# Reordering the last block-sum step and the opening of the d=2 gate product sequence

A Trainium2 kernel in Tile, reviewed for correctness before it was run.

## The reference

~~~python
import jax, jax.numpy as jnp
from jax import lax
import numpy as np
D_MODEL = 1024
BATCH = 1
SEQ = 1024
DEPTH = 1
CHUNK = 128
GM_GROUPS = 8
GM_WIDTH = 512
GM_GROUP_DIM = GM_WIDTH // GM_GROUPS
N_HEADS = 8
N_KV_HEADS = 2
HEAD_DIM = 64
Q_PER_KV = N_HEADS // N_KV_HEADS
Q_WIDTH = N_HEADS * HEAD_DIM
KV_WIDTH = N_KV_HEADS * HEAD_DIM
WINDOW = 128
BLOCK = 128
N_BRANCH = 2
D_FF = ((-(-8 * D_MODEL // 3) + 255) // 256) * 256
IN_WIDTH = 2 * GM_WIDTH + Q_WIDTH + 2 * KV_WIDTH + N_BRANCH * D_MODEL
N_MOD = 6
EPS = 1e-6
NEG_INF = -1e30
kernel_name = "hybrid_gmlp_swa_alibi_adaln_encoder"
def rmsnorm(x, gain):
    xf = x.astype(jnp.float32)
    y = xf * lax.rsqrt(jnp.mean(xf * xf, axis=-1, keepdims=True) + EPS)
    return (y * gain.astype(jnp.float32)).astype(x.dtype)
def alibi_slopes():
    h = jnp.arange(1, N_HEADS + 1, dtype=jnp.float32)
    return jnp.exp2(-8.0 * h / N_HEADS)
def gmlp_branch(u, v, v_gain, w_s, b_s):
    b, s, _ = u.shape
    u = jax.nn.gelu(u)
    v = rmsnorm(jax.nn.gelu(v), v_gain)
    v = v.reshape(b, s // CHUNK, CHUNK, GM_GROUPS, GM_GROUP_DIM)
    mixed = jnp.einsum('gts,bnsgc->bntgc', w_s, v) + b_s.T[None, None, :, :, None]
    return u * mixed.reshape(b, s, GM_WIDTH)
def window_attention_branch(q, k, v, q_gain, k_gain, sink):
    b, s, _ = q.shape
    nb = s // BLOCK
    q = rmsnorm(q.reshape(b, s, N_HEADS, HEAD_DIM), q_gain)
    k = rmsnorm(k.reshape(b, s, N_KV_HEADS, HEAD_DIM), k_gain)
    v = v.reshape(b, s, N_KV_HEADS, HEAD_DIM)
    qb = q.reshape(b, nb, BLOCK, N_KV_HEADS, Q_PER_KV, HEAD_DIM)
    def band(t):
        tp = jnp.pad(t, ((0, 0), (BLOCK, BLOCK), (0, 0), (0, 0)))
        tp = tp.reshape(b, nb + 2, BLOCK, N_KV_HEADS, HEAD_DIM)
        return jnp.concatenate([tp[:, :-2], tp[:, 1:-1], tp[:, 2:]], axis=2)
    kb, vb = band(k), band(v)
    logits = jnp.einsum('bnqkgd,bnskd->bnkgqs', qb, kb).astype(jnp.float32) * (HEAD_DIM ** -0.5)
    qi = jnp.arange(BLOCK)[:, None]
    kj = jnp.arange(3 * BLOCK)[None, :]
    dist = jnp.abs(kj - BLOCK - qi)
    kpos = jnp.arange(nb)[:, None] * BLOCK - BLOCK + jnp.arange(3 * BLOCK)[None, :]
    valid = (dist <= WINDOW)[None] & ((kpos >= 0) & (kpos < s))[:, None, :]
    slopes = alibi_slopes().reshape(N_KV_HEADS, Q_PER_KV)
    bias = -slopes[:, :, None, None] * dist.astype(jnp.float32)[None, None]
    logits = jnp.where(valid[None, :, None, None], logits + bias[None, None], NEG_INF)
    sink_logit = jnp.broadcast_to(
        sink.astype(jnp.float32).reshape(1, 1, N_KV_HEADS, Q_PER_KV, 1, 1),
        logits.shape[:-1] + (1,))
    probs = jax.nn.softmax(jnp.concatenate([logits, sink_logit], axis=-1), axis=-1)[..., :-1]
    out = jnp.einsum('bnkgqs,bnskd->bnqkgd', probs.astype(vb.dtype), vb)
    return out.reshape(b, s, Q_WIDTH)
def hybrid_layer(x, c, w_ada, b_ada, norm1_g, w_in, gm_v_g, gm_w_s, gm_b_s,
                 q_norm_g, k_norm_g, attn_sink, w_a, w_b, w_o, norm2_g,
                 w_ffn_in, w_ffn_out):
    mod = jax.nn.silu(c) @ w_ada + b_ada
    sh1, sc1, gt1, sh2, sc2, gt2 = jnp.split(mod[:, None, :], N_MOD, axis=-1)
    h = rmsnorm(x, norm1_g) * (1.0 + sc1) + sh1
    z = h @ w_in
    cuts = np.cumsum([GM_WIDTH, GM_WIDTH, Q_WIDTH, KV_WIDTH, KV_WIDTH, D_MODEL]).tolist()
    u, v, q, k, va, gate_a, gate_b = jnp.split(z, cuts, axis=-1)
    a_out = gmlp_branch(u, v, gm_v_g, gm_w_s, gm_b_s) @ w_a
    b_out = window_attention_branch(q, k, va, q_norm_g, k_norm_g, attn_sink) @ w_b
    merged = jax.nn.sigmoid(gate_a) * a_out + jax.nn.sigmoid(gate_b) * b_out
    x = x + gt1 * (merged @ w_o)
    h2 = rmsnorm(x, norm2_g) * (1.0 + sc2) + sh2
    f_gate, f_up = jnp.split(h2 @ w_ffn_in, 2, axis=-1)
    x = x + gt2 * ((jax.nn.silu(f_gate) * f_up) @ w_ffn_out)
    return x
def setup_inputs(seed: int = 0) -> dict:
    key = jax.random.key(seed)
    ks = jax.random.split(key, 20)
    f32 = jnp.float32
    def nrm(k, shape, scale):
        return jax.random.normal(k, shape, f32) * scale
    def gain(k, shape):
        return 1.0 + 0.02 * jax.random.normal(k, shape, f32)
    L, D = DEPTH, D_MODEL
    return {
        "x": nrm(ks[0], (BATCH, SEQ, D), 1.0),
        "c": nrm(ks[1], (BATCH, D), 1.0),
        "w_ada": nrm(ks[2], (L, D, N_MOD * D), 0.5 * D ** -0.5),
        "b_ada": nrm(ks[3], (L, N_MOD * D), 0.02),
        "norm1_g": gain(ks[4], (L, D)),
        "w_in": nrm(ks[5], (L, D, IN_WIDTH), D ** -0.5),
        "gm_v_g": gain(ks[6], (L, GM_WIDTH)),
        "gm_w_s": nrm(ks[7], (L, GM_GROUPS, CHUNK, CHUNK), CHUNK ** -0.5),
        "gm_b_s": gain(ks[8], (L, GM_GROUPS, CHUNK)),
        "q_norm_g": gain(ks[9], (L, HEAD_DIM)),
        "k_norm_g": gain(ks[10], (L, HEAD_DIM)),
        "attn_sink": nrm(ks[11], (L, N_HEADS), 0.5),
        "w_a": nrm(ks[12], (L, GM_WIDTH, D), GM_WIDTH ** -0.5),
        "w_b": nrm(ks[13], (L, Q_WIDTH, D), Q_WIDTH ** -0.5),
        "w_o": nrm(ks[14], (L, D, D), D ** -0.5),
        "norm2_g": gain(ks[15], (L, D)),
        "w_ffn_in": nrm(ks[16], (L, D, 2 * D_FF), D ** -0.5),
        "w_ffn_out": nrm(ks[17], (L, D_FF, D), D_FF ** -0.5),
    }
def reference(x, c, w_ada, b_ada, norm1_g, w_in, gm_v_g, gm_w_s, gm_b_s,
              q_norm_g, k_norm_g, attn_sink, w_a, w_b, w_o, norm2_g,
              w_ffn_in, w_ffn_out):
    for l in range(DEPTH):
        x = hybrid_layer(x, c, w_ada[l], b_ada[l], norm1_g[l], w_in[l], gm_v_g[l],
                         gm_w_s[l], gm_b_s[l], q_norm_g[l], k_norm_g[l], attn_sink[l],
                         w_a[l], w_b[l], w_o[l], norm2_g[l], w_ffn_in[l], w_ffn_out[l])
    return x
_drawn_inputs = setup_inputs
def setup_inputs(seed=0):
    import zlib
    import numpy as np
    out = dict(_drawn_inputs(seed))
    spreads = {}
    factors = {'b_ada': 2.792,
     'norm1_g': 8.0,
     'gm_v_g': 8.0,
     'gm_b_s': 8.0,
     'q_norm_g': 8.0,
     'k_norm_g': 8.0,
     'attn_sink': 8.0,
     'norm2_g': 8.0}
    for name, (base, spread) in spreads.items():
        noise = np.random.default_rng([zlib.crc32(name.encode()), seed]).standard_normal(out[name].shape)
        drawn = base * np.exp(spread * noise) if base else spread * noise
        out[name] = __import__('jax').numpy.asarray(drawn.astype(out[name].dtype))
    for name, factor in factors.items():
        out[name] = (out[name] * factor).astype(out[name].dtype)
    return out
~~~

## The kernel before

This version deadlocked:

~~~text
DeadlockException: Deadlock detected!
Tile wh_857_4163 (needed by I-4165, InstTensorCopy from kernel.py::66) is waiting for a slot of tag 'wh' of pool 'wpool' (bufs=3); all of that tag's slots are held by wh_840_4072, wh_842_4076, wh_849_4128.
Tile hs_878_4298 (needed by I-4300, InstDMACopy from kernel.py::111) is waiting for a slot of tag 'hs' of pool 't2' (bufs=2); all of that tag's slots are held by hs_855_4159, hs_856_4160.
If the tiles on a line above must be live at the same time, raise bufs= for their tag or give some of them another tag.
  line 1682, in kernel: with _tile.TileContext(nc) as tc:
~~~

Parts that the change does not touch are left out, as marked.

~~~python
from contextlib import ExitStack
import concourse.bass as bass
import concourse.tile as tile
from concourse import mybir
from concourse.masks import make_identity
from concourse._compat import with_exitstack
F32 = mybir.dt.float32
F32R = mybir.dt.float32r
BF16 = mybir.dt.bfloat16
AF = mybir.ActivationFunctionType
ALU = mybir.AluOpType
AX = mybir.AxisListType
PSUM = bass.MemoryType.PSUM
P = 128
D = 1024
S = 1024
KT = D // P
HALF = 512
NT = HALF // P
NB = S // P
GW = 512
GROUPS = 8
HD = 64
NH = 8
NKV = 2
QPK = NH // NKV
DFF = 2816
NF = DFF // P
EPS = 1e-6
NEG = -1e30
UNIT = 1024
FA, FB, FC = 2, 1, 4
# ... lines 33 to 56 left out
):
# ... lines 58 to 70 left out
    V, A, G, T = (Engine(e) for e in (nc.vector, nc.scalar, nc.gpsimd, nc.tensor))
    pool = lambda name, bufs=1, **kw: tc.tile_pool(name=name, bufs=bufs, **kw)
# ... lines 73 to 75 left out
    mid = ctx.enter_context(pool("mid", 8))
    t2 = ctx.enter_context(pool("t2", 4))
    small = ctx.enter_context(pool("small", 4))
    dram = ctx.enter_context(tc.tile_pool(name="dram", bufs=1, space=bass.MemoryType.DRAM))
# ... lines 80 to 86 left out
    def mm_bank():
        return psum.tile([P, 512], F32, tag="mm", name=nm("mm"))
    def at_bank():
        return psum.tile([P, 512], F32, tag="at", name=nm("at"))
    def tmp(dt=F32):
        return t2.tile([P, 512], dt, tag="t2", name=nm("t2"))
    def stream(tag):
        return t2.tile([P, 512], F32, tag=tag, name=nm(tag), bufs=2)
    def midt(dt, shape):
        return mid.tile([P, 2048], dt, tag="mid", name=nm("mid")).rearrange(
            "p (a b) -> p a b", a=shape
        )
    def hid():
        return hpool.tile([P, 2048], F32R, tag="h", name=nm("h")).rearrange(
# ... lines 101 to 103 left out
    def jt(dt, shape):
        return jpools[0].tile([P, 2048], dt, tag="j", name=nm("j")).rearrange(
            "p (a b) -> p a b", a=shape
        )
    def sm(n, name):
        return small.tile([P, n], F32, tag=name, name=nm(name))
# ... lines 110 to 113 left out
    def after(ins, prev):
        if prev is not None:
            tc.add_manual_dep(
# ... lines 117 to 120 left out
    def raw_unit(src):
        r = wpool.tile([P, UNIT], F32, tag="raw", name=nm("raw"))
        load(r, src)
        return r
    def unit(src, eng=None, raw=None):
        r = raw if raw is not None else raw_unit(src)
        h = wpool.tile([P, UNIT], F32R, tag="wh", name=nm("wh"))
        l = wpool.tile([P, UNIT], F32R, tag="wl", name=nm("wl"))
# ... lines 129 to 135 left out
    ident = const.tile([P, P], F32, tag="ident", name="ident")
    make_identity(nc, ident)
    identr = const.tile([P, P], F32R, tag="identr", name="identr")
    V.tensor_copy(identr, ident)
    ones = const.tile([P, P], F32, tag="ones", name="ones")
    V.memset(ones, 1.0)
    zeros = const.tile([P, P], F32R, tag="zeros", name="zeros")
    V.tensor_scalar(zeros, ones, 0.0, None, op0=ALU.mult)
    nhalf = const.tile([P, 16], F32, tag="nhalf", name="nhalf")
    V.memset(nhalf, -0.5)
    epsc = const.tile([P, 1], F32, tag="epsc", name="epsc")
    V.memset(epsc, EPS)
    cc = const.tile([P, 72], F32, tag="cc", name="cc")
    bada, g1c, g2c, bsT = cc[:, :48], cc[:, 48:56], cc[:, 56:64], cc[:, 64:72]
    badap = const.tile([P, 48], F32, tag="badap", name="badap")
    def load_cond():
        crow = wpool.tile([P, UNIT], F32, tag="raw", name="crow")[0:1, :]
# ... lines 153 to 163 left out
    mod = const.tile([P, 48], F32, tag="mod", name="mod")
    acc_mod = const.tile([P, 48], F32, tag="acc_mod", name="acc_mod")
    SH1, SC1, GT1, SH2, SC2, GT2 = (8 * i for i in range(6))
    def ada_dot(r, col):
        V.scalar_tensor_tensor(
# ... lines 169 to 171 left out
    def ada_end(col, gain=None):
        o = mod[:, col : col + 1]
        if gain is None:
            V.tensor_scalar(o, acc_mod[:, col : col + 1], bada[:, col : col + 1],
# ... lines 176 to 185 left out
    x1d = dram.tile([D, S], F32, tag="x1d", name="x1d")
    NP = NF // 2
    wS = dram.tile([NP, P, 4 * HALF], F32, tag="wS", name="wS")
    tA = dram.tile([NP, P, 4 * HALF], F32, tag="tA", name="tA")
    tB = dram.tile([NP, P, 4 * HALF], F32, tag="tB", name="tB")
    rows_d = lambda n, name, w=HALF: dram.tile([n, P, w], F32, tag=name, name=name)
# ... lines 192 to 196 left out
    silu_c = cpool.tile([P, D], F32, tag="c", name="silu_c")
    rows = apool.tile([P, GW + 2 * HD + NH], F32, tag="rows", name="rows")
    vgain, gq, gk = rows[:, :GW], rows[:, GW : GW + HD], rows[:, GW + HD : GW + 2 * HD]
    sinkb = rows[:, GW + 2 * HD :]
    gqk = apool.tile([P, HD], F32, tag="gqk", name="gqk")
    nsink = apool.tile([P, NH], F32, tag="nsink", name="nsink")
    bias = apool.tile([P, NH, 384], BF16, tag="bias", name="bias")
# ... lines 204 to 222 left out
    kbuf = apool.tile([P, 2, NKV, 5 * P], F32R, tag="kbuf", name="kbuf")
# ... lines 224 to 240 left out
    def ss_tile():
        return small.tile([P, 640], F32, tag="ss", name=nm("ss"), bufs=1)
    rcol = [const.tile([P, 5], F32, tag=f"rcol{i}", name=f"rcol{i}") for i in range(4)]
# ... lines 244 to 250 left out
    def modulate(src, rb, k, sc, sh, hH, hL, dst):
        shift = mod[:, sh + k : sh + k + 1]
        V.scalar_tensor_tensor(out=dst, in0=src, scalar=mod[:, sc + k : sc + k + 1], in1=rb,
                               op0=ALU.mult, op1=ALU.mult)
        A.activation(hH, dst, AF.Identity, bias=shift)
# ... lines 256 to 276 left out
    def v_tile(ps):
        vt = attp.tile([P, 2, P], F32R, tag="vt", name=nm("vt"), bufs=5)
# ... lines 279 to 312 left out
    def q_split(q):
        q3 = q.rearrange("p (h d) -> p h d", d=HD)
        out = []
        for g in range(2):
            qg = q3[:, g * 4 : g * 4 + 4, :]
            qhl = attp.tile([P, 512], F32R, tag="pt", name=nm("qhl"), bufs=6)
# ... lines 319 to 334 left out
    def scores(b, koff, kv, qs):
# ... lines 336 to 340 left out
        for j in range(QPK):
# ... lines 342 to 345 left out
            lb = attp.tile([P, 384], F32, tag="lb", name=nm("lb"), bufs=8)[:, :n]
            V.tensor_tensor_reduce(
                out=lb, in0=ps[:, :n], in1=bias[:, h, c0 : c0 + n], op0=ALU.add,
                op1=ALU.min, scale=-1.0, scalar=nsink[:, h : h + 1], accum_out=nmx[:, j : j + 1],
            )
            lbs.append(lb)
        return lbs, nmx, sm(QPK, "es")
    def exps(lbs, nmx, es, kv):
        V.tensor_tensor(es, sinkb[:, kv * QPK : (kv + 1) * QPK], nmx, op=ALU.add)
        den = sm(QPK, "den")
        for j in range(QPK):
            act[0] = after(A.activation(lbs[j], lbs[j], AF.Exp, bias=nmx[:, j : j + 1], scale=-1.0,
                                        accum_out=den[:, j : j + 1]), act[0])
        act[0] = after(A.activation(es, es, AF.Exp), act[0])
# ... lines 360 to 365 left out
    def transposed(lbs):
        pts = []
        for c in range(0, lbs[0].shape[-1], P):
# ... lines 369 to 371 left out
            pH = attp.tile([P, 512], F32R, tag="pt", name=nm("pH"), bufs=6)
            pL = attp.tile([P, 512], F32R, tag="pt", name=nm("pL"), bufs=6)
# ... lines 374 to 391 left out
    EARLY = 6
    Q = HALF
# ... lines 394 to 418 left out
    def ada_next(more=True):
        if not ada_ahead:
            return
        col, gain, r = ada_ahead.pop(0)
        ada_dot(r, col)
        ada_end(col, gain)
        if more:
            ada_load()
    ada_halves = []
    def ada_half_load(tag="hs"):
        if ada_queue:
            col, gain = ada_queue.pop(0)
            t = [stream(tag) for _ in range(2)]
            for i in range(2):
                load(t[i], w_ada2[col - GT1][:, i * 512 : (i + 1) * 512])
            ada_halves.append((col, gain, t))
    def ada_pair_load():
        i = ada_queue[0][0] - GT1
        t = midt(F32, 2)
        store(t, w_ada2[i : i + 2].rearrange("a p b -> p a b"))
        for j in range(2):
            col, gain = ada_queue.pop(0)
            ada_ahead.append((col, gain, t[:, j, :]))
    def ada_half(more=None):
        if not ada_halves:
            return
        col, gain, t = ada_halves.pop(0)
        part = sm(16, "part")[:, :1]
        for i, acc_col in enumerate((acc_mod[:, col : col + 1], part)):
            V.scalar_tensor_tensor(out=t[i], in0=t[i], scalar=1.0,
                                   in1=silu_c[:, i * 512 : (i + 1) * 512], op0=ALU.mult,
                                   op1=ALU.mult, accum_out=acc_col)
        added(acc_mod[:, col : col + 1], part)
        ada_end(col, gain)
        if more:
            ada_half_load(more)
    def x_rows(hf, k):
        return xT[k * P : (k + 1) * P, hf * HALF : (hf + 1) * HALF]
    def flat(t):
        return t.rearrange("p a b -> p (a b)")
    def added(dst, src):
        V.tensor_tensor(dst, dst, src, op=ALU.add)
    next_x = {}
    def x_square(i):
        if i == 0:
            next_x["ms"] = sm(8, "xms")
        t, c = i // 2, i % 2
        xk = stream("hs")
        load(xk, xr[t * P : (t + 1) * P, c * 512 : (c + 1) * 512])
        A.activation(xk, xk, AF.Square, accum_out=next_x["ms"][:, i : i + 1])
    def x_rstd():
        m = next_x["ms"].rearrange("p (t c) -> p t c", c=2)
        s = sm(4, "xs4")
        V.tensor_tensor(s, m[:, :, 0], m[:, :, 1], op=ALU.add)
        rstd(s, NT, rcol[1])
    dsh = const.tile([P, 16], F32, tag="dsh", name="dsh")[:, :4]
    blk = {}
    chunk = {}
    def block_load(k, name):
        if k < 4:
            chunk[name] = stream("hs" if name[0] == "a" else "xs")
            store(chunk[name], (x0d if name[0] == "a" else x1sd)[4 * int(name[1]) + k])
    def block_part(name, k, src, kind, bias=None):
        if k == 0:
            blk[name] = (kind(), kind())
        h, l = (x[:, k, :] for x in blk[name])
        if bias is None:
            A.copy(h, src)
            return lambda: V.tensor_tensor(l, src, h.bitcast(F32), op=ALU.subtract)
        A.activation(h, src, AF.Identity, bias=bias)
        return lambda: V.scalar_tensor_tensor(out=l, in0=src, scalar=bias, in1=h.bitcast(F32),
                                              op0=ALU.add, op1=ALU.subtract)
    def block_sums(k, part, kinds):
        c = slice(k, k + 1)
        a0, a1, b0, b1 = (chunk[x] for x in ("a0", "a1", "b0", "b1"))
        if part == 0:
            if k == 0:
                V.tensor_tensor(dsh, mod[:, SH1 + 4 : SH1 + 8], mod[:, SH1 : SH1 + 4], op=ALU.subtract)
            V.tensor_tensor(b1, b1, b0, op=ALU.subtract)
            low3 = block_part("T3", k, b1, kinds[1], dsh[:, c])
            V.tensor_tensor(b0, b0, a0, op=ALU.subtract)
            low1 = block_part("T1", k, b0, kinds[1])
            low3()
            added(b1, a0)
            low2 = block_part("T2", k, b1, kinds[1], mod[:, SH1 + 4 + k : SH1 + 5 + k])
            if k < 3:
                low1()
            low2()
            if k == 3:
                low1()
            block_load(k + 1, "b0")
            for x in blk["B22"]:
                A.activation(x[:, k, :], x[:, k, :].bitcast(F32), AF.Copy, scale=-1.0)
            return
        low = block_part("B11", k, a0, kinds[0], mod[:, SH1 + k : SH1 + k + 1])
        low1 = block_part("B21", k, a1, kinds[0], mod[:, SH1 + 4 + k : SH1 + 5 + k])
        low()
        low1()
        block_load(k + 1, "a0")
        V.tensor_tensor(a1, b1, a1, op=ALU.subtract)
        low = block_part("T4", k, a1, kinds[2])
        block_load(k + 1, "b1")
        low()
        block_load(k + 1, "a1")
    raws, gunits, acc, held = {}, {}, {}, []
    def gate_load(d):
        raws[d] = raw_unit(w_ga[d]), raw_unit(w_gb[d])
    def gate_prep_a(d):
        gunits[d] = [unit(None, V, raws[d][0])]
    def gate_sums(d):
        r, b = raws[d]
        s1 = tmp()
        V.tensor_tensor(s1, b[:, :Q], b[:, Q:], op=ALU.add)
        added(b[:, :Q], r[:, :Q])
        added(r[:, :Q], s1)
        added(r[:, Q:], r[:, :Q])
        raws[d] = r, b, s1
    def begin_split(src, n=UNIT):
        h, l = (wpool.tile([P, UNIT], F32R, tag=x, name=nm(x)) for x in ("wh", "wl"))
        A.copy(h, src)
        return (h, l), lambda: V.tensor_tensor(l, src, h.bitcast(F32), op=ALU.subtract)
    def gate_prep_b(d):
        w, low = begin_split(raws[d][1])
        h, l, s1 = tmp(F32R), tmp(F32R), raws[d][2]
        A.copy(h, s1)
        gunits[d] += [w, None, (h, l)]
        return low, lambda: V.tensor_tensor(l, s1, h.bitcast(F32), op=ALU.subtract)
    def gate_prep_c(d):
        gunits[d][2], low = begin_split(raws.pop(d)[0])
        return low
    GSTEP = ((0, 0, "B11", 0), (1, 0, "T3", 1), (0, 1, "B21", 0), (2, 0, "T2", 2),
             (1, 1, "T4", 1), (3, 0, "T1", 2), (2, 1, "B22", 2))
    def gate_step(d, i):
        u, part, name, b = GSTEP[i]
        first = i in (0, 1, 3)
        if first:
            acc[d, b] = at_bank() if b == 2 else mm_bank()
        w, t, bank = gunits[d][u], blk[name], acc[d, b]
        for k in range(4):
            ks = slice(part * Q + k * P, part * Q + (k + 1) * P)
            for j, (p, q) in enumerate(((0, 0), (0, 1), (1, 0))):
                T.matmul(bank, w[p][:, ks], t[q][:, k, :], start=first and k + j == 0,
                         stop=k == 3 and j == 2, skip_group_check=True)
    gate_t, base_t, branch_t = {}, {}, {}
    def gate_evict(d, i):
        bank, g, c = acc[d, GSTEP[i][3]], gate_t.get(d), base_t.get(d)
        if i == 0:
            base_t[d] = stream("xs")
            A.copy(base_t[d], bank)
            gate_t[d] = midt(F32, 4)
        elif i == 2:
            A.activation(g[:, 0, :], bank, AF.Tanh, scale=0.5)
        else:
            o = g[:, (3, None, 1, 1, 3, 2)[i - 1], :]
            x, op = (bank, ALU.add) if i in (1, 4) else (o if i == 5 else c, ALU.subtract)
            V.tensor_tensor(o, x, (o if i == 4 else c) if x is bank else bank, op=op)
            if i > 3:
                A.activation(o, o, AF.Tanh, scale=0.5 if i == 6 else -0.5)
    def branch_load(d):
        branch_t[d] = midt(F32, 4)
        store(flat(branch_t[d]), pd[d])
    def gating(d, hf=None, out=None):
        g, b = gate_t[d], branch_t[d]
        cs = slice(0, 4) if hf is None else slice(2 * hf, 2 * hf + 2)
        V.scalar_tensor_tensor(out=g[:, cs, :], in0=g[:, cs, :], scalar=1.0, in1=b[:, cs, :],
                               op0=ALU.add, op1=ALU.mult)
        for h in range(2) if hf is None else (hf,):
            o = g[:, 2 * h, :] if out is None or h else out
            V.tensor_tensor(o, g[:, 2 * h, :], g[:, 2 * h + 1, :], op=ALU.add)
            if out is None or h:
                store(md[h][d], o)
    def half(hf):
        base = hf * NT
        koff = 0 if hf == 0 else NT - 1
        if hf == 0:
# ... lines 594 to 622 left out
            root = sm(5, "ms")
            A.activation(root, total[:, : NT + 1], AF.Sqrt, scale=1.0 / D, bias=epsc)
            ada_dot(r[:, 0, :], SC1)
            ada_end(SC1, g1c[:, 0:1])
            ada_dot(r[:, 1, :], SH1)
            V.reciprocal(rcol[0], root)
            wq = unit(None, V, wq0)
            wk = [wpool.tile([P, UNIT], F32R, tag=x, name=nm(x)) for x in ("wh", "wl")]
# ... lines 631 to 649 left out
        for k in range(KT):
            if hf == 0:
                x = xt[k]
                h4 = hl4[:, k, :]
                sh = mod[:, SH1 + k : SH1 + k + 1]
                if 0 < k < KT - 1:
                    r = ada_pair(k + 1)
                V.scalar_tensor_tensor(out=x, in0=x, scalar=mod[:, SC1 + k : SC1 + k + 1], in1=rb,
                                       op0=ALU.mult, op1=ALU.mult)
                ada_end(SH1 + k)
                A.activation(hH[k // 4][:, k % 4, :], x[:, :HALF], AF.Identity, bias=sh)
                if k == 0:
# ... lines 662 to 670 left out
                if k < KT - 1:
                    ada_end(SC1 + k + 1, g1c[:, k + 1 : k + 2])
                    ada_dot(r[:, 1, :], SH1 + k + 1)
                store(x0d[k], x[:, :HALF])
                if k == 7:
# ... lines 676 to 722 left out
        for b in range(3):
            w = 512 if hf == 0 and b < 2 else 256
            r = attp.tile([P, 512], F32, tag="pt", name=nm("kraw"), bufs=6)
# ... lines 726 to 744 left out
        def begin_unit():
            r = raw_unit(srcs.pop(0))
            h, l = (wpool.tile([P, UNIT], F32R, tag=x, name=nm(x)) for x in ("wh", "wl"))
# ... lines 748 to 790 left out
        if hf == 0:
# ... lines 792 to 799 left out
            def x_mod(k):
# ... lines 801 to 805 left out
                if k < KT:
                    xk = xks[k]
                    V.scalar_tensor_tensor(out=xk, in0=xk, scalar=mod[:, SC1 + k : SC1 + k + 1],
                                           in1=next_x["rb"], op0=ALU.mult, op1=ALU.mult)
                    store(x1sd[k], xk)
                    A.activation(h_next[0][k // 4][:, k % 4, :], xk, AF.Identity,
                                 bias=mod[:, SH1 + k : SH1 + k + 1])
                if k:
                    x_low(k - 1)
            def x_low(k):
                hi, lo = (t[k // 4][:, k % 4, :] for t in h_next)
                V.scalar_tensor_tensor(out=lo, in0=xks.pop(k),
                                       scalar=mod[:, SH1 + k : SH1 + k + 1],
                                       in1=hi.bitcast(F32), op0=ALU.add, op1=ALU.subtract)
        vps = [mm_bank() for _ in range(NT)]
# ... lines 821 to 831 left out
        kdt = mid.tile([P, 2048], F32, tag="mid", name=nm("kd")).rearrange(
# ... lines 833 to 880 left out
        for s in range(nw):
# ... lines 882 to 895 left out
            if s == nw - 1:
                for vg in vgs:
                    act[0] = after(A.activation(vg, vg, AF.Gelu_apprx_tanh), act[0])
                for t, vg in enumerate(vgs[:3]):
                    V.tensor_tensor_reduce(
                        out=stream("hs"), in0=vg, in1=vg, op0=ALU.mult, op1=ALU.add,
                        scale=1.0, scalar=0.0, accum_out=vr[:, t : t + 1])
            if s:
                i, kv = work[s - 1]
# ... lines 905 to 917 left out
        for t, vg in enumerate(vgs):
            cs = slice(t * HD, (t + 1) * HD)
            v3 = vg.rearrange("p (g d) -> p g d", d=HD)
            A.activation(vH[:, :, cs], v3, AF.Identity, scale=vr[:, t : t + 1])
            V.scalar_tensor_tensor(
                out=vL[:, :, cs], in0=v3, scalar=vr[:, t : t + 1], in1=vH[:, :, cs].bitcast(F32),
# ... lines 924 to 946 left out
        def gate_act(pg):
            sg = tmp()
            A.activation(sg, pg, AF.Tanh, scale=0.5)
            return sg
        sgs = [gate_act(pg) for pg in gates0]
# ... lines 952 to 969 left out
        else:
            apool_ctx.close()
            jpools.append(ffn_ctx.enter_context(pool("j", 6, reuse_waits="tile")))
            kinds = (lambda: midt(F32R, 4)), (lambda: jt(F32R, 4)), hid
            blk["B22"] = (hH[1], hL[1])
            for x in ("b0", "a0", "b1", "a1"):
                block_load(0, x)
            jobs.extend((2 * k + p, lambda k=k, p=p: block_sums(k, p, kinds))
                        for k in range(4) for p in range(2))
        for d in range(KT):
            in_order[0] = d < 2
            if 0 < d < KT - 1:
                wab.append(unit(None, V, abr.pop(0)))
                if d + 2 + hf < KT:
                    abr.append(raw_unit(w_ab[d + 2 + hf]))
            elif d:
                if hf == 0:
                    early.append(unit(None, V, early_raw[0]))
                else:
                    gate_sums(2)
                    for low in gate_prep_b(2):
                        low()
            if hf and d == 5:
                gate_load(2)
            if hf and d == 6:
                gate_prep_a(2)
            ms = []
            for br, t in ((1, (oH, oL)), (0, (gH, gL))):
                if hf and d == KT - 1 and br == 0:
                    held.append((wab[d], t))
                    continue
                pb = mm_bank()
                for k in range(4):
                    kc = slice(br * Q + k * P, br * Q + (k + 1) * P)
                    mm3(pb, (wab[d][0][:, kc], wab[d][1][:, kc]), (t[0][:, k, :], t[1][:, k, :]),
                        k == 0, k == 3)
                if d < 2:
                    sg = gates.pop(0)
                    V.scalar_tensor_tensor(out=sg, in0=sg, scalar=1.0, in1=pb, op0=ALU.add,
                                           op1=ALU.mult)
                    ms.append(sg)
                else:
                    c = tmp()
                    A.copy(c, pb)
                    j = 2 * hf + br
                    nc.scalar.dma_start(pd[d][:, j * Q : (j + 1) * Q], c)
            if d < 2:
                V.tensor_tensor(ms[0], ms[0], ms[1], op=ALU.add)
                store(md[hf][d], ms[0])
            in_order[0] = False
            while jobs and jobs[0][0] <= d:
                jobs.pop(0)[1]()
            if hf == 0:
                ada_next(d < 4)
                if d > 5:
                    early_raw.append(raw_unit((w_q[0], w_kv[0])[d - 6]))
        if hf == 0:
            early.append(unit(None, V, early_raw[1]))
    half(0)
    half(1)
    def held_projection():
        w, t = held.pop()
        pb = at_bank()
        for k in range(4):
            kc = slice(k * P, (k + 1) * P)
            mm3(pb, (w[0][:, kc], w[1][:, kc]), (t[0][:, k, :], t[1][:, k, :]), k == 0, k == 3)
        c = tmp()
        A.copy(c, pb)
        nc.scalar.dma_start(pd[KT - 1][:, 2 * Q : 3 * Q], c)
    m0 = []
    def m_tiles(kind):
        return [(kind(F32R, 4), kind(F32R, 4)) for _ in range(2)]
    m_src = {}
    def m_load(m, hf, k, t=None):
        m_src[k] = t = stream("hs") if t is None else t
        store(t, md[hf][k])
    def m_split(m, k):
        h, l = (x[:, k % 4, :] for x in m[k // 4])
        split(m_src.pop(k), h, l)
    ada_half_load()
    for d in range(2, KT):
        last = d == KT - 1
        in_order[0] = True
        if d == 2:
            low_c = gate_prep_c(d)
            gate_step(d, 1)
            low_c()
            gate_load(d + 1)
            gate_step(d, 3)
            gate_step(d, 0)
            gate_evict(d, 0)
            held_projection()
            gate_evict(d, 1)
            gate_evict(d, 3)
            gate_prep_a(d + 1)
            gate_step(d, 4)
            gate_evict(d, 4)
            branch_load(d)
            branch_load(d + 1)
            gate_step(d, 2)
            gate_evict(d, 2)
            gate_sums(d + 1)
            low_b, low_s = gate_prep_b(d + 1)
            gate_step(d, 5)
            gate_evict(d, 5)
            low_b()
            low_s()
            ada_half("hs")
            continue
        gate_step(d, 0)
        gate_evict(d, 0)
        gate_step(d - 1, 6)
        low_c = gate_prep_c(d)
        gate_evict(d - 1, 6)
        low_c()
        if not last:
            gate_load(d + 1)
        gate_step(d, 1)
        gate_evict(d, 1)
        gate_step(d, 2)
        gate_evict(d, 2)
        if d > 2:
            if last:
                m0.extend(m_tiles(midt))
                for k in range(2):
                    m_load(m0, 0, k)
                m_src[6] = tmp()
                gating(d - 1, None, m_src[6])
            else:
                gating(d - 1)
        if not last:
            branch_load(d + 1)
            ada_half("hs")
        gate_step(d, 3)
        gate_evict(d, 3)
        if not last:
            gate_prep_a(d + 1)
        else:
            wo_next = unit(w_o[0], V)
            for k in (0, 1):
                m_split(m0, k)
                m_load(m0, 0, k + 2)
        gate_step(d, 4)
        gate_evict(d, 4)
        if not last:
            gate_sums(d + 1)
            low_b, low_s = gate_prep_b(d + 1)
        else:
            m_split(m0, 6)
            for k in (2, 3):
                m_split(m0, k)
                m_load(m0, 0, k + 2)
            m_src[7] = tmp()
            gating(d, 0, m_src[7])
        gate_step(d, 5)
        gate_evict(d, 5)
        if not last:
            low_b()
            if d in (3, 4, 5, 6):
                ada_half("hs")
            low_s()
            ada_half("hs" if d < KT - 2 else None)
    in_order[0] = False
    for k in (4, 5, 7):
        m_split(m0, k)
    gate_step(KT - 1, 6)
    gate_evict(KT - 1, 6)
    gating(KT - 1, 1)
    m = m0
    for hf in range(2):
        if hf == 1:
            h2[0] = [[hid(), hid()], [hid(), hid()]]
            x1B.extend([midt(F32, 4), midt(F32, 4)])
            h2m.extend([midt(F32, 4), midt(F32, 4)])
            for part in range(2):
                firsts[part] = flat(jt(F32R, 4))
        ss = ss_tile()[:, :HALF]
        def mod2(d):
# ... lines 1148 to 1151 left out
        for d in range(KT):
# ... lines 1153 to 1181 left out
            x1 = tmp() if hf == 0 else x1B[d // 4][:, d % 4, :]
            V.scalar_tensor_tensor(out=x1, in0=pw, scalar=mod[:, GT1 + d : GT1 + d + 1], in1=xk,
                                   op0=ALU.mult, op1=ALU.add)
            sumsq(x1, d == 0, ss)
# ... lines 1186 to 1210 left out
    def fpt(name):
        return jt(F32R, 4)
    B11, B21 = ((h2[0][0][q], h2[0][1][q]) for q in range(2))
    T1, T2 = ((fpt(f"{n}h"), fpt(f"{n}l")) for n in ("tt1", "tt2"))
    def split_low(src, h, l):
        V.tensor_tensor(l, src, h.bitcast(F32), op=ALU.subtract)
# ... lines 1217 to 1223 left out
    def wtiles(n=UNIT):
        h = wpool.tile([P, UNIT], F32R, tag="wh", name=nm("wh"))
        l = wpool.tile([P, UNIT], F32R, tag="wl", name=nm("wl"))
        return h[:, :n], l[:, :n]
    RG, RU, U = {}, {}, {}
    def gate_raw(f):
        r = wpool.tile([P, UNIT], F32, tag="raw", name=nm("raw"))
# ... lines 1231 to 1237 left out
    def load_up(f):
        if f < NF:
            RU[f] = ups[f % 2]
            dma(RU[f], w_up[f])
    def prep(f, u, part):
        g, r = RG[f], RU.get(f)
        if part == 0:
            if u == 1:
                V.tensor_tensor(ws[:, Q:], r[:, :Q], r[:, Q:], op=ALU.add)
# ... lines 1247 to 1260 left out
    STEPS = ((0, 0, "B11", "a", True), (0, 1, "B21", "b", True), (1, 0, "T2", "a", False),
             (1, 1, "T1", "c", True), (2, 1, "T3", "a", False), (2, 0, "B22", "c", False),
             (3, 0, "T4", "a", False))
    BLK = {"B11": B11, "B21": B21, "T1": T1, "T2": T2}
    banks, keep, hidden = {}, {}, {}
    def product(f, i):
        u, part, t, b, first = STEPS[i]
        t = BLK[t]
        if first:
# ... lines 1270 to 1272 left out
        for k in range(4):
            ks = slice(part * Q + k * P, part * Q + (k + 1) * P)
            h, l = w[0][:, ks], w[1][:, ks]
            x, y = t[0][:, k, :], t[1][:, k, :]
# ... lines 1277 to 1279 left out
    def plain_row(f):
        o = banks[f, "x"] = at_bank()
        w = U[f, 3]
        for part, t in enumerate((B11, B21)):
            for k in range(4):
                ks = slice(part * Q + k * P, part * Q + (k + 1) * P)
                for j, (p, q) in enumerate(((0, 0), (0, 1), (1, 0))):
                    T.matmul(o, w[p][:, ks], t[q][:, k, :], start=part + k + j == 0,
                             stop=part == 1 and k == 3 and j == 2)
    def hidden_tiles(f):
        e, t = divmod(f, 2)
        if e not in hidden:
            hidden[e] = [mid.tile([P, 2048], F32, tag="mid", name=nm("hid"))]
# ... lines 1293 to 1330 left out
    def hidden_sums(f):
        e, t = divmod(f, 2)
        if t == 0:
            hidden[e].append(mid.tile([P, 2048], F32, tag="mid", name=nm("hid")))
# ... lines 1335 to 1348 left out
    def load_out(e):
        wo_raw[e] = mid.tile([P, 2048], F32, tag="mid", name=nm("wo"))
        for t in range(2):
            pool_dma(wo_raw[e][:, t * UNIT : (t + 1) * UNIT], w_out[2 * e + t])
    def out_sums(e, part):
        w = wo_raw[e]
        a11, a21, a12, a22 = (w[:, i * Q : (i + 1) * Q] for i in range(4))
        out, a, b = ((a22, a21, a22), (a21, a11, a21), (a11, a22, a11), (a12, a11, a12))[part]
        V.tensor_tensor(out, a, b, op=ALU.add)
        if part == 3:
            pool_dma(wS[e], w)
    X0, X1 = x1B
    SHA = lambda k: mod[:, SH2 + k : SH2 + k + 1]
    chain = []
    def scaled(x, k, col, rb):
        V.scalar_tensor_tensor(out=x[:, k, :], in0=x[:, k, :], scalar=mod[:, SC2 + col : SC2 + col + 1],
                               in1=rb, op0=ALU.mult, op1=ALU.mult)
    def low(src, t, k):
        V.tensor_tensor(t[1][:, k, :], src, t[0][:, k, :].bitcast(F32), op=ALU.subtract)
    def t1_sum(k):
        V.tensor_tensor(X0[:, k, :], h2m[0][:, k, :], X0[:, k, :], op=ALU.subtract)
        A.copy(T1[0][:, k, :], X0[:, k, :])
    def t2_sum(k):
        V.scalar_tensor_tensor(out=X0[:, k, :], in0=X1[:, k, :], scalar=SHA(k + 4),
                               in1=X0[:, k, :], op0=ALU.add, op1=ALU.add)
        A.copy(T2[0][:, k, :], X0[:, k, :])
    def t34_sum(q, k):
        m = h2m[q][:, k, :]
        V.scalar_tensor_tensor(out=m, in0=X0[:, k, :], scalar=SHA(k + 4 * q), in1=m,
                               op0=ALU.subtract, op1=ALU.subtract)
        A.copy(BLK[("T3", "T4")[q]][0][:, k, :], m)
    def b22_low(k):
        t = BLK["B22"]
        V.scalar_tensor_tensor(out=t[1][:, k, :], in0=X1[:, k, :], scalar=SHA(k + 4),
                               in1=t[0][:, k, :].bitcast(F32), op0=ALU.add, op1=ALU.subtract)
    def b22_high(k):
        A.activation(BLK["B22"][0][:, k, :], X1[:, k, :], AF.Identity, bias=SHA(k + 4))
    def chain_12(rb):
        for k in range(4):
# ... lines 1388 to 1390 left out
            if k:
                chain.append(lambda k=k: low(X0[:, k - 1, :], T2, k - 1))
            chain.append(lambda k=k: low(X0[:, k, :], T1, k))
            chain.append(lambda k=k: t2_sum(k))
        chain.append(lambda: low(X0[:, 3, :], T2, 3))
    def chain_rest():
        def new_block(name):
            if name == "B22":
                BLK[name] = (fpt("b22h"), fpt("b22l"))
                for k in range(4):
                    b22_high(k)
            else:
                BLK[name] = (midt(F32R, 4), midt(F32R, 4))
        for name, q in (("T3", 0), ("B22", None), ("T4", 1)):
            for k in range(4):
                if q is None:
                    chain.append(lambda k=k: (k or new_block("B22"), b22_low(k)))
                    continue
                chain.append(lambda k=k, q=q, name=name: (k or new_block(name), t34_sum(q, k)))
                if k:
                    chain.append(lambda k=k, q=q, name=name:
                                 low(h2m[q][:, k - 1, :], BLK[name], k - 1))
            if q is not None:
                chain.append(lambda q=q, name=name: low(h2m[q][:, 3, :], BLK[name], 3))
    def run_chain(n):
        for _ in range(n):
            if chain:
                chain.pop(0)()
    PLAIN = ((0, 3),)
# ... lines 1420 to 1430 left out
    def out_row(e, t, d):
        return w_out[2 * e + t][:, d * Q : (d + 1) * Q]
    def blk(x, i):
        return lambda e: x[e][:, i * Q : (i + 1) * Q]
    OUT = (
        (lambda e: out_row(e, 0, 0), blk(tA, 0), 1, True),
        (lambda e: out_row(e, 1, 0), blk(tA, 2), 1, False),
        (blk(wS, 1), blk(tB, 2), 0, True),
        (lambda e: out_row(e, 1, 1), blk(tB, 3), 0, False),
        (blk(wS, 3), blk(tB, 0), 1, True),
        (blk(wS, 0), blk(tB, 1), 1, False),
        (blk(wS, 2), blk(tA, 3), 1, False),
    )
    work = [(i, e) for i in range(7) for e in range(NP)]
    raws, ready = {}, {}
    outp = []
    def fetch(n):
        if n < len(work):
            i, e = work[n]
            if outp:
                r = outp[0].tile([P, UNIT], F32, tag="raw2", name=nm("raw2"))
            else:
                r = wpool.tile([P, UNIT], F32, tag="raw", name=nm("raw"))
# ... lines 1454 to 1456 left out
    def split_step(n):
        if n < len(work):
            if n % 5 < 3:
                ready[n] = wtiles()
            else:
                ready[n] = [outp[0].tile([P, UNIT], F32R, tag=f"o{x}", name=nm(f"o{x}"), bufs=2)
                            for x in "hl"]
            split2(raws[n], *ready[n])
    with tc.manual_schedule():
        U[4, 0], U[5, 0], U[0, 0], U[1, 0] = early
        buf = mid.tile([P, 2048], F32, tag="mid", name=nm("ws"))
        ws, ups = buf[:, :UNIT], (buf[:, UNIT:], cpool.tile([P, UNIT], F32, tag="c", name="ru"))
# ... lines 1469 to 1557 left out
        def finish(i, d, bank):
            gt = mod[:, GT2 + d : GT2 + d + 1]
            if i == 0:
                A.copy(c1[:, d, :], bank)
# ... lines 1562 to 1579 left out
        def finish_rest(i, d):
            if i == 3:
                o = acc[0][1][:, d, :]
                V.scalar_tensor_tensor(out=o, in0=c1[:, d, :], scalar=mod[:, GT2 + d : GT2 + d + 1],
                                       in1=o, op0=ALU.mult, op1=ALU.add)
            elif i == 5:
# ... lines 1586 to 1593 left out
        ngt = sm(4, "ngt")
        V.tensor_scalar(ngt, mod[:, GT2 + 4 : GT2 + 8], -1.0, None, op0=ALU.mult)
        def step_mm(n, d):
            i, e = work[n]
# ... lines 1598 to 1669 left out
def kernel(**inputs):
# ... lines 1671 to 1677 left out
    for name, a in _layout(inputs).items():
        arrays[f"in_{name}_dram"] = a
        args.append(nc.dram_tensor(f"in_{name}_dram", a.shape, _mybir.dt.from_np(a.dtype), kind="ExternalInput").ap())
    args.append(nc.dram_tensor("out_0_dram", (1024, 1024), _mybir.dt.float32, kind="ExternalOutput").ap())
# ... lines 1682 to 1687 left out
~~~

## The change

The gate products for d=2 begin while the last branch projection of the second half is still held back, so its weight unit occupies one of three weight slots. The change runs two products that need only the already prepared units, then the held projection, and splits the third unit only after that. The remaining products and evictions of d=2 are put in an order that frees the first unit before the next one is prepared. The last `block_sums` step (k=3) is reordered to produce its blocks in roughly the order in which the new product sequence consumes them.

~~~diff
--- before.py
+++ after.py
@@ -490,8 +490,33 @@
                                               op0=ALU.add, op1=ALU.subtract)
     def block_sums(k, part, kinds):
         c = slice(k, k + 1)
         a0, a1, b0, b1 = (chunk[x] for x in ("a0", "a1", "b0", "b1"))
+        b11 = lambda: block_part("B11", k, a0, kinds[0], mod[:, SH1 + k : SH1 + k + 1])
+        b21 = lambda: block_part("B21", k, a1, kinds[0], mod[:, SH1 + 4 + k : SH1 + 5 + k])
+        t2 = lambda: block_part("T2", k, b1, kinds[1], mod[:, SH1 + 4 + k : SH1 + 5 + k])
+        if k == 3 and part == 0:
+            low = b11()
+            V.tensor_tensor(b1, b1, b0, op=ALU.subtract)
+            low1 = block_part("T3", k, b1, kinds[1], dsh[:, c])
+            low()
+            low2 = b21()
+            low1()
+            low2()
+            for x in blk["B22"]:
+                A.activation(x[:, k, :], x[:, k, :].bitcast(F32), AF.Copy, scale=-1.0)
+            return
+        if k == 3:
+            V.tensor_tensor(b0, b0, a0, op=ALU.subtract)
+            added(b1, a0)
+            low = t2()
+            V.tensor_tensor(a1, b1, a1, op=ALU.subtract)
+            low1 = block_part("T4", k, a1, kinds[2])
+            low()
+            low = block_part("T1", k, b0, kinds[1])
+            low1()
+            low()
+            return
         if part == 0:
             if k == 0:
                 V.tensor_tensor(dsh, mod[:, SH1 + 4 : SH1 + 8], mod[:, SH1 : SH1 + 4], op=ALU.subtract)
             V.tensor_tensor(b1, b1, b0, op=ALU.subtract)
@@ -499,20 +524,16 @@
             V.tensor_tensor(b0, b0, a0, op=ALU.subtract)
             low1 = block_part("T1", k, b0, kinds[1])
             low3()
             added(b1, a0)
-            low2 = block_part("T2", k, b1, kinds[1], mod[:, SH1 + 4 + k : SH1 + 5 + k])
-            if k < 3:
-                low1()
+            low2 = t2()
+            low1()
             low2()
-            if k == 3:
-                low1()
             block_load(k + 1, "b0")
             for x in blk["B22"]:
                 A.activation(x[:, k, :], x[:, k, :].bitcast(F32), AF.Copy, scale=-1.0)
             return
-        low = block_part("B11", k, a0, kinds[0], mod[:, SH1 + k : SH1 + k + 1])
-        low1 = block_part("B21", k, a1, kinds[0], mod[:, SH1 + 4 + k : SH1 + 5 + k])
+        low, low1 = b11(), b21()
         low()
         low1()
         block_load(k + 1, "a0")
         V.tensor_tensor(a1, b1, a1, op=ALU.subtract)
@@ -1050,25 +1071,25 @@
     for d in range(2, KT):
         last = d == KT - 1
         in_order[0] = True
         if d == 2:
-            low_c = gate_prep_c(d)
             gate_step(d, 1)
-            low_c()
-            gate_load(d + 1)
-            gate_step(d, 3)
             gate_step(d, 0)
             gate_evict(d, 0)
             held_projection()
+            low_c = gate_prep_c(d)
             gate_evict(d, 1)
+            low_c()
+            gate_load(d + 1)
+            gate_step(d, 2)
+            gate_evict(d, 2)
+            branch_load(d)
+            branch_load(d + 1)
+            gate_step(d, 3)
             gate_evict(d, 3)
             gate_prep_a(d + 1)
             gate_step(d, 4)
             gate_evict(d, 4)
-            branch_load(d)
-            branch_load(d + 1)
-            gate_step(d, 2)
-            gate_evict(d, 2)
             gate_sums(d + 1)
             low_b, low_s = gate_prep_b(d + 1)
             gate_step(d, 5)
             gate_evict(d, 5)
~~~

## The check

The check is the build for the chip, then a run in the instruction-level simulator with its race detector on. The run must end, and the outputs must be finite and agree with the reference within bounds. The ways it can end:

A. it passes
B. a data race: two accesses to the same memory (SBUF, PSUM or DRAM) that nothing orders, a PSUM bank conflict among them
C. a semaphore race: a wait that different increments can meet, or an increment or clear that is not ordered with a wait and can change what the wait sees
D. deadlock or hang: instructions wait on each other for ever, whether the build finds the cycle, the simulator stops, or the run times out
E. NaN or inf turns up in an output or on the way
F. wrong values: finite, but they differ from the reference by more than the check allows
G. a read of memory that was never written or still holds another tile's data, or an access out of bounds
H. the build refuses the kernel: no space, an operand or instruction that the hardware rules do not allow, or a check of the builder such as low-precision accumulation
I. the chip stops the program with an error

## The review, before the run

**Slots of `wh`/`wl` (bufs=3), the cause of the old deadlock.** Counting names to `wh_857` shows the three holders. `wh_840` is `wab[7]`, kept by `held`. `wh_842` is unit 0 of d=2 and `wh_849` is unit 1. The waiting tile is unit 2, from `gate_prep_c(2)`. The old order put `gate_step(d, 3)`, which reads unit 2, ahead of `held_projection()`, the last reader of `wab[7]`.

In the new order PE runs steps 1, 0, held, 2, 3, 4, 5.
- Steps 1 and 0 read only units 1 and 0.
- The held matmuls release `wab[7]`, and `gate_prep_c` takes that slot.
- `gate_prep_a(3)` needs unit 0's slot, whose last reader, step 2, is now earlier.
- `gate_prep_b(3)` needs unit 1's slot, free after step 4.
- At d=3, `gate_prep_c(3)` takes unit 2's slot after `gate_step(d - 1, 6)`.

No step needs a fourth slot.

**Cross-engine cycle, assuming each engine keeps code order.** ACT runs base copy, held copy, unit-2 copy, tanh of evict 2. Vector runs evict 1, `low_c`, evict 3, `gate_prep_a(3)`, evict 4. Step 3 waits for `low_c`, which waits for the unit-2 copy and so for the held matmuls. All of these are earlier on their own engines, so the chain is acyclic.

**`t2` (4 slots).** The unit-3 pair lives until step 5. The d=7 copy and the held copy leave by DMA. `s1(3)` and the high half fit. The low half is first written in `low_s()`, after step 5 frees the old pair. This is safe.

**`hs` and `xs` (2 each).** The old `hs_878` wait followed from Vector being stuck behind the first deadlock. The k=3 chunks finish in `block_sums(3, 1)`, so `ada_half_load` and `base_t[2]` get their slots. `base_t[2]` and `base_t[3]` overlap as exactly two.

**`mid` (8).** B11 and B21 hold 4; `gate_t[2]` and two branch tiles make 7; `gate_t[3]` makes 8. If the held operand also sits there, it leaves at the held projection. `gate_t[2]` is first written by evict 1, ahead of the moved `branch_load` calls. `gating(2)` precedes `branch_load(4)`.

**PSUM.** Only indices 0, 1 and 3 set `start` and take a bank. The order has evict 0 before step 2, evict 1 before step 4, and evict 3 before step 5. Each partial sum is therefore read before the next product is added. Evict 4 still follows evict 3 and evict 5 follows evict 1, so `g[:, 1]` and `g[:, 3]` are built in the right order. The held bank and `acc[2, 2]` are separate `at` tiles, and the held one now comes first.

**`gunits[2][2]`.** It is `None` until `gate_prep_c`. Steps 1, 0 and 2 do not touch it, and step 3 comes after `low_c()`.

**k=3 values.**
- Part 0 takes B11 from a0, T3 from b1−b0 and B21 from the original a1. All three low parts are issued before part 1 overwrites b1 or a1.
- Part 1 makes b0−a0 for T1, (b1−b0)+a0 for T2, and that minus a1 for T4. These are the same expressions as before.
- Row 3 of all six computed blocks is written, and row 3 of B22 is negated once.
- Chunks for k=3 are all loaded in the k=2 jobs, and block tiles exist from k=0.
- For k<3 the sequence is unchanged.

**Python scope.** The local `t2` lambda shadows the pool only inside `block_sums`. `stream` and `tmp` close over the outer name, and `block_sums` uses no pool directly. The lambdas capture names that are not rebound.

**Races.** Everything goes through Tile tiles, DRAM tiles included; the in-place updates are ordinary WAR pairs that it tracks. The held DMA writes `pd[KT - 1][:, 2 * Q : 3 * Q]`, the slice skipped in `half(1)`, and it is read only by `branch_load(7)` at d=6.

**Least trusted place.** The slot budget after d=2 deserves least trust, since the previous version never got past it. The d=3 trip and the `last` branch (`wo_next`, `m0`, `m_src[6]`, `m_src[7]`) were traced and fit, but the omitted lines hide the PSUM and `h` pool sizes.

Chances: A 0.83, B 0.02, C 0.01, D 0.08, E 0.01, F 0.03, G 0.01, H 0.01, I 0.00.

Forecast: A.

## The result

The version passed the check.

## Why

**Which tile waited before.** In the earlier version the printed tile names fit one per `nm` call.
- Half 1, d=6: `wab.append(unit(None, V, abr.pop(0)))` gives `wh_840` (`wab[7]`), and `gate_prep_a(2)` gives `wh_842`. Two banks and two copies follow, 844 to 847.
- d=7: `s1` is 848, `gate_prep_b(2)` gives `wh_849`, its `wl` and two `t2` tiles (850 to 852), then one bank and one copy.
- `ada_half_load()` takes `hs_855` and `hs_856`. The next name, `wh_857`, is unit 2 in `gate_prep_c(2)`.

Code order there was: `wab[7]` written and put in `held`, unit 2 split, `gate_step(d, 3)`, `held_projection()`. Unit 2 waited for a slot. Unit 0 is last read by step 2 and unit 1 by step 4, both later still. `wab[7]` is last read by `held_projection()`, which stood behind step 3, a reader of unit 2.

Two things held it there: the PE's code order, if `in_order[0]` keeps it (those lines are left out), and the `at` tag. Step 3's bank is created and first written before the held bank of the same tag.

The `hs` wait was a consequence. Counting on, `hs_878` is the load inside `ada_half("hs")` at the end of d=2, and it needs Vector reads that come after the stuck split.

**Why the new order is free of it.** The PE runs steps 1 and 0, which read units 1 and 0, then the held matmuls. None of these needs unit 2. `gate_prep_c(d)` follows and gets the slot of `wab[7]`, and step 3 comes after `low_c()`. The held bank is now the first of the two `at` tiles. Moving unit 2's split and step 3 back ahead of `held_projection()` would restore the same cycle; step 3 moved alone would index `gunits[2][2]` while it is still `None`.

**Bank reuse.** Bank 0 is started by step 0, copied by evict 0, then extended by step 2. Bank 1 has evict 1 between steps 1 and 4; bank 2 has evict 3 between steps 3 and 5, and evict 5 before step 6, which runs in the d=3 trip. The banks are tracked tiles, so each read and the later add are ordered. Evict 1 placed after step 4 would have read a sum with T4's product already in it, giving wrong finite values.

**Gate rows.** Evict 4 adds to the `g[:, 1]` that evict 3 wrote, and evict 5 subtracts from the `g[:, 3]` that evict 1 wrote. Both orders survive the move.

**Row k=3.** Part 0 computes `b1 - b0` while `b0` is still original, and finishes both halves of B21 before part 1 runs `V.tensor_tensor(a1, b1, a1, op=ALU.subtract)`. Part 1 forms `b0 - a0`, adds `a0` into `b1`, and subtracts `a1` from that for T4. Moving `b21()` below the overwrite of `a1` would have filled B21 from T4's source.

**Later slots.** `gate_prep_a(3)` reuses unit 0's slot after step 2. `gate_prep_b(3)` reuses unit 1's after step 4. `low_s()` first writes the new `t2` low half after step 5 has read the old pair.

**What stays open.** The two parts of the change ran together; neither was run alone. The recorded cycle is explained by the d=2 order alone, so the `block_sums` reorder appears to be about readiness, but that is not run. The earlier place of step 2 also looks unnecessary for breaking this cycle; not run.

## On a chip

The Trainium skill's page "PSUM — Partial Sum Buffer" says the hardware allows a synchronised read of a partial sum in the middle of a group, which is what evictions 0, 1, 3 and 5 do, and each `[P, 512]` F32 accumulator fills one 2 KiB bank. Nothing shown is a run on a chip, so the real timing and the accuracy of the ScalarE functions there remain open.

## The review in hindsight

The forecast was right. The deciding step was following the PE's order against the three `wh` slots: "Steps 1 and 0 read only units 1 and 0" and "The held matmuls release `wab[7]`, and `gate_prep_c` takes that slot." That ties the old report to one reader placed too early and shows that reader moved behind the release.

The review stated "Counting names to `wh_857` shows the three holders" without setting the count out; the numbers do bear it out, down to `hs_855` and `hs_856` just before the waiter. It noted that the held `at` bank "now comes first" but only as a PSUM remark. In the old order it came second, which is a second reason the old held projection could not overtake step 3.

Its remark that step 2 now comes earlier is correct. In the old order the PE's step 4 and step 2 did not depend on `gate_prep_a(3)`, so that move does not appear to be what broke the cycle. The least trusted place, the budget after d=2, was a fair choice, since the earlier build had stopped before it was shown to fit.

## What to carry to other kernels

When a slot deadlock names a waiter and its holders, find each holder's last reader and check whether any reader of the waiting tile stands before it on the same engine, or before it in the first-write order of another tag such as a PSUM bank. Here the release was moved ahead of the waiter's first consumer, and the version passed without another buffer. After such a move, recheck every accumulator read between two products and every in-place source that a moved step reads.
